# A change to a kernel

A Trainium2 kernel in Tile. Each change is traced through the code before it is run; then its result is given, and at the end why.

## The inputs

From the reference program:

~~~python
D_MODEL = 1024
BATCH = 1
SEQ = 512
DEPTH = 2
GRID_W = 64
CTX_LEN = 256
D_MIX = 2 * D_MODEL
GROUP_W = D_MIX // 4
A_HEAD = 128
A_HEADS = GROUP_W // A_HEAD
A_CHUNK = 32
LB_FLOOR = 1e-30
B_HEADDIM = 64
B_HEADS = GROUP_W // B_HEADDIM
B_GROUPS = 2
B_STATE = 128
B_CONV = 4
XBC_W = GROUP_W + 2 * B_GROUPS * B_STATE
C_BLOCKS = 8
C_BLOCK = GROUP_W // C_BLOCKS
C_CONV = 4
C_POW = 8.0
D_HEAD = 128
D_HEADS = GROUP_W // D_HEAD
ROPE_BASE = 10000.0
SCAN_CHUNK = 64
CONV4_PAD = (2, 1)
D_FF = 2816
FFN_CONV = 3
ALPHA = (2 * DEPTH) ** 0.25
BETA = (8 * DEPTH) ** -0.25
EPS = 1e-6
IN_SPLITS = (GROUP_W,) * 5 + (GROUP_W, XBC_W, 2 * B_HEADS) + (GROUP_W,) * 2 + (GROUP_W,) * 4
D_IN = sum(IN_SPLITS)
kernel_name = "hybrid_hgrn2_ssd_rglru_retention_dit"
~~~

The reference program's inputs, by name, type and shape:

~~~text
x: float32 [1, 512, 1024]
c: float32 [1, 1024]
ctx: float32 [1, 256, 1024]
c_ctx: float32 [1024]
ada_w: float32 [2, 1024, 6144]
ada_b: float32 [2, 6144]
w_in: float32 [2, 1024, 7184]
hgrn_lb_logits: float32 [2, 2, 512]
hgrn_norm_w: float32 [2, 512]
ssm_conv_w: float32 [2, 4, 1024]
ssm_conv_b: float32 [2, 1024]
ssm_dt_bias: float32 [2, 2, 8]
ssm_a_log: float32 [2, 2, 8]
ssm_d: float32 [2, 8]
ssm_norm_w: float32 [2, 512]
lru_conv_w: float32 [2, 4, 512]
lru_conv_b: float32 [2, 512]
lru_wa: float32 [2, 2, 8, 64, 64]
lru_ba: float32 [2, 2, 512]
lru_wi: float32 [2, 2, 8, 64, 64]
lru_bi: float32 [2, 2, 512]
lru_lambda: float32 [2, 2, 512]
ret_decay_logit: float32 [2, 2, 4]
w_out: float32 [2, 2048, 1024]
ln1_g: float32 [2, 1024]
ln1_b: float32 [2, 1024]
ffn_w_in: float32 [2, 1024, 5632]
ffn_conv_w: float32 [2, 3, 2816]
ffn_conv_b: float32 [2, 2816]
ffn_w_out: float32 [2, 2816, 1024]
ln2_g: float32 [2, 1024]
ln2_b: float32 [2, 1024]
~~~

## The kernel

This version passes the check below. Parts that the changes do not touch are left out, as marked.

~~~python
import re
from contextlib import ExitStack, contextmanager, nullcontext
import numpy as np
import concourse.bass as bass
import concourse.tile as tile
from concourse import mybir
from concourse._compat import with_exitstack
F32 = mybir.dt.float32
F32R = mybir.dt.float32r
U8 = mybir.dt.uint8
AF = mybir.ActivationFunctionType
ALU = mybir.AluOpType
D_MODEL = 1024
SEQ = 512
CTX = 256
DEPTH = 2
T = SEQ + CTX
NCH = T // 128
D_FF = 2816
NHID = D_FF // 128
GRID_W = 64
ROPE_BASE = 10000.0
ALPHA = (2 * DEPTH) ** 0.25
EPS = 1e-6
LB_FLOOR = 1e-30
ADD, SUB, MULT, MIN, MAX = ALU.add, ALU.subtract, ALU.mult, ALU.min, ALU.max
# ... lines 27 to 38 stand in the diff
        out.append((name, pos, pos + n))
        pos += n
    return out, pos
SMALL_COLS = [("ln1_g", 8), ("ln1_b", 8), ("ln2_g", 8), ("ln2_b", 8), ("ssm_conv_w", 32), ("ssm_conv_b", 8),
              ("lru_conv_w", 16), ("lru_conv_b", 4), ("lru_ba", 8), ("lru_bi", 8), ("lru_lambda", 8),
              ("ffn_conv_w", 66), ("ffn_conv_b", 22), ("hgrn_lb_logits", 16)]
SMALL_ROWS = [("ret_decay_logit", 8), ("ssm_dt_bias", 16), ("ssm_a_log", 16), ("ssm_d", 8)]
SMALL, SMALL_W = _small_layout()
DIRECT = ["x", "ctx", "ada_w", "ada_b", "w_in", "hgrn_norm_w", "ssm_norm_w", "w_out", "ln1_g", "ln1_b", "ln2_g",
          "ln2_b", "ffn_w_in", "ffn_w_out"]
def host_arrays(inputs):
    out = {n: np.ascontiguousarray(inputs[n]) for n in DIRECT}
    col = lambda a: a.reshape(-1, 128).T
    small = []
    for l in range(DEPTH):
        parts = [col(inputs[n] if n == "hgrn_lb_logits" else inputs[n][l]) for n, _ in SMALL_COLS]
        parts += [np.tile(inputs[n][l].reshape(1, -1), (128, 1)) for n, _ in SMALL_ROWS]
        small.append(np.concatenate(parts, axis=1))
    out["small"] = np.ascontiguousarray(np.stack(small))
# ... lines 58 to 67 left out
class Plan:
    def __init__(self, lives=None):
        self.count = {k: 0 for k in SLOTS}
        self.first = {k: [] for k in SLOTS}
        self.places = None
        self.peak = {}
        if lives is not None:
            self.places = {}
            for kind, spans in lives.items():
                last = [-1] * SLOTS[kind]
                out = []
                for a, b in spans:
                    j = min(range(len(last)), key=lambda i: last[i])
                    assert last[j] < a, f"{kind}: {sum(x >= a for x in last) + 1} tiles live at once"
                    out.append(j)
# ... lines 83 to 85 left out
    def tag(self, kind, nc):
        n = self.count[kind]
        self.count[kind] += 1
        self.first[kind].append(len(nc.cur_bb.bb.instructions))
        return f"{kind}_{n}" if self.places is None else f"{kind}_{self.places[kind][n]}"
    def name(self, kind, name):
        return f"{name}__{kind}{self.count[kind] - 1}"
    def finish(self, nc):
        if self.places is not None:
            return
        last = {}
        for n, i in enumerate(nc.cur_bb.bb.instructions):
            for kind, j in re.findall(r"__([a-z0-9]{2})(\d+)_", str(i)):
# ... lines 99 to 114 left out
SEGS = [(0, 256), (256, 768)]
LAT = [(256, 768)]
# ... lines 117 to 152 left out
def hybrid_backbone_kernel(ctx: ExitStack, tc: tile.TileContext, I: dict, out: bass.AP, plan):
    nc = tc.nc
    V, A, G, PE, SY = nc.vector, nc.scalar, nc.gpsimd, nc.tensor, nc.sync
    HP = tc.high_priority
    con = ctx.enter_context(tc.tile_pool(name="con", bufs=1))
    wrp = ctx.enter_context(tc.tile_pool(name="wrp", bufs=3))
    wsp = ctx.enter_context(tc.tile_pool(name="wsp", bufs=WSP))
    ubp = ctx.enter_context(tc.tile_pool(name="ubp", bufs=4))
    t3p = ctx.enter_context(tc.tile_pool(name="t3p", bufs=1))
    smp = ctx.enter_context(tc.tile_pool(name="smp", bufs=1))
    ppp = ctx.enter_context(tc.tile_pool(name="ppp", bufs=3, space=bass.MemoryType.PSUM))
    pmp = ctx.enter_context(tc.tile_pool(name="pmp", bufs=1, space=bass.MemoryType.PSUM))
    drp = ctx.enter_context(tc.tile_pool(name="drp", bufs=1, space=bass.MemoryType.DRAM))
    pools = dict(t3=t3p, s1=smp, ss=smp, pm=pmp)
    def slot(kind, shape, name, dtype=F32):
        return pools[kind].tile(shape, dtype, tag=plan.tag(kind, nc), name=plan.name(kind, name))
    def t3(name, dtype=F32):
        return slot("t3", [128, T3W], name, dtype)
    def pm(name="pm"):
        return slot("pm", [128, 512], name)
    def pp():
        return ppp.tile([128, 512], F32, tag="pp", name="pp")
    def sm(shape, name):
        n = int(np.prod(shape[1:]))
        t = slot("ss", [128, 32], name) if n <= 32 else slot("s1", [128, 256], name)
        t = t[0:shape[0], :n]
        return t.rearrange("p (a b) -> p a b", b=shape[2]) if len(shape) == 3 else t
    def after(x):
        return tc.issue_after(x.ins) if x is not None else nullcontext()
# ... lines 182 to 184 left out
    SY.dma_start(out=base, in_=I["base"])
# ... lines 186 to 190 left out
    hres = drp.tile([T, D_MODEL], F32, name="hres")
# ... lines 192 to 202 left out
    SY.dma_start(out=craw, in_=I["cond"].rearrange("p (k r) -> p k r", r=2))
# ... lines 204 to 206 left out
    class Weights:
        def __init__(self, parts, kt, gain=None):
# ... lines 209 to 211 left out
            with HP():
                for k0 in range(0, kt, 2 * kpp):
                    k1 = min(kt, k0 + 2 * kpp)
                    raw = wrp.tile([128, 2 * WQ], F32, tag="wr", name="wr")
                    rv = raw[:, :(k1 - k0) * n].rearrange("p (k n) -> p k n", n=n)
                    c0 = 0
                    for p in parts:
                        SY.dma_start(out=rv[:, :, c0:c0 + p.shape[1]],
                                     in_=p[k0 * 128:k1 * 128, :].rearrange("(k p) n -> p k n", p=128))
                        c0 += p.shape[1]
# ... lines 222 to 224 left out
                    for q0 in range(k0, k1, kpp):
                        m = (min(k1, q0 + kpp) - q0) * n
                        hi = wsp.tile([128, WQ], F32R, tag="wh", name="wh")
# ... lines 228 to 231 left out
                        self.t.append((hi, lo))
        def part(self, k, j):
            q = k % self.kpp
            return self.t[k // self.kpp][j][:, q * self.n:(q + 1) * self.n]
        def h(self, k):
            return self.part(k, 0)
        def l(self, k):
            return self.part(k, 1)
    wunit = Weights
    def proj_T(w, u, rng, evac):
        uh, ul = u
        for ct in range(w.n // 128):
            cs = slice(ct * 128, (ct + 1) * 128)
            for t0, t1 in rng:
                ps = pp()
                n = 0
                for k in range(8):
                    for a, b in ((w.l(k), uh), (w.h(k), ul), (w.h(k), uh)):
                        PE.matmul(ps[:, :t1 - t0], a[:, cs], b[k // 4][:, k % 4, t0:t1],
                                  start=n == 0, stop=n == 23)
                        n += 1
# ... lines 253 to 258 stand in the diff
        for c in toks:
            ts = slice(c * 128, (c + 1) * 128)
            ps = pp()
            n = 0
            for k in range(8):
                for a, b in ((ul, w.h(k)), (uh, w.l(k)), (uh, w.h(k))):
                    PE.matmul(ps[:, :nn], a[k // 4][:, k % 4, ts], b, start=n == 0, stop=n == 23)
                    n += 1
            with HP():
                evac(c, ps)
            yield 2.6
    modT = [con.tile([128, 6, 8, 2], F32, name=f"modT{l}") for l in range(DEPTH)]
    def ada_runs(grp):
        runs = []
        for j, (blk, c0) in enumerate(grp):
            if runs and runs[-1][1] == blk and runs[-1][2] + 256 * runs[-1][3] == c0:
                runs[-1][3] += 1
            else:
                runs.append([j, blk, c0, 1])
        return runs
    def ada_bias(l, grp):
        abn = sm([128, 256], "abn")
        for j, (blk, c0) in enumerate(grp):
            b0 = blk * 1024 + c0
            SY.dma_start(out=abn[32 * j:32 * j + 32, :], in_=I["ada_b"][l, b0:b0 + 256][None, :].broadcast_to([32, 256]))
# ... lines 284 to 291 left out
    def adaln(l, groups, bias=None):
        for grp in groups:
            ps = pm("ada")
            runs = ada_runs(grp)
            abn = bias
            for k in range(8):
                if len(runs) == 1:
                    raw = [wrp.tile([128, 2 * WQ], F32, tag="wr", name="wr")]
                else:
                    raw = [t3("adw") for _ in runs]
                for x, (j, blk, c0, n) in enumerate(runs):
                    front["SP"] = SY.dma_start(
                        out=raw[x][:, :n * 256], in_=I["ada_w"][l, k * 128:(k + 1) * 128,
                                                               blk * 1024 + c0:blk * 1024 + c0 + n * 256])
                with HP():
                    for x, (j0, blk, c0, n) in enumerate(runs):
# ... lines 308 to 310 left out
                if abn is None:
# ... lines 312 to 315 left out
            pt = pm("adat")
            for b in range(2):
                front["PE"] = PE.transpose(pt[:, b * 128:(b + 1) * 128], nat[:, b * 128:(b + 1) * 128], ident)
            for j, blk, c0, n in runs:
                k0 = c0 // 128
# ... lines 321 to 323 left out
                if blk in (2, 5):
                    for r in range(2):
                        SY.dma_start(out=gated[l, blk // 3, r, c0:c0 + 256 * n].rearrange("(j n) -> j n", j=n),
# ... lines 327 to 329 left out
    def params(l):
        st = {}
        PT = con.tile([128, SMALL_W], F32, name=f"PT{l}")
        SY.dma_start(out=PT, in_=I["small"][l])
# ... lines 334 to 392 left out
    def make_u(u, c, src, sc, sh):
# ... lines 394 to 396 left out
        for q in range(4):
            pt = pm("ut")
# ... lines 399 to 420 left out
    def projA(l, u, hf, dtr, st):
        st.update(l=l, hf=hf)
        win = I["w_in"][l]
        col = lambda nm: win[:, OFF[nm] + hf * 256:OFF[nm] + hf * 256 + 256]
        f2 = {(h, p): t3(f"f{h}{p}") for h in range(2) for p in range(2)}
        i = [t3(f"i{p}") for p in range(2)]
        def ev_i(c, ps):
            A.copy(v3(i[c // 3][:, :768], 256)[:, c % 3, :], ps[:, :256])
            if dtr is not None:
                A.copy(dtr[:, c, :], ps[:, 256:272])
        parts = [col("a_i")]
        if dtr is not None:
            parts.append(win[:, OFF["b_dt"]:OFF["b_dt"] + 16])
        yield from proj_N(wunit(parts, 8), u, range(6), ev_i)
        for d, nm in ((0, "a_fw"), (1, "a_bw")):
            def ev_f(ct, t0, t1, ps, d=d):
                A.copy(f2[ct, t0 // PW][:, d * PW:(d + 1) * PW], ps[:, :t1 - t0])
            yield from proj_T(wunit([col(nm)], 8), u, FULL2, ev_f)
        q = [t3(f"q{h}") for h in range(2)]
        def ev_q(ct, t0, t1, ps):
            A.copy(q[ct][:, t0:t1], ps[:, :t1 - t0])
        yield from proj_T(wunit([col("a_q")], 8), u, FULL2 if l == 0 else LAT, ev_q)
        st.update(f2=f2, i=i, q=q)
    def state_chain(Sin, d, dlt, dec, nparts=3):
        order = [0, 1, 2, 3, 4, 5] if d == 0 else [1, 0, 5, 4, 3, 2]
        for a, b in zip(order[:-1], order[1:]):
# ... lines 447 to 451 left out
    def prepA(st, prm):
# ... lines 453 to 455 left out
        with HP():
# ... lines 457 to 468 left out
    def mixA_head(st, prm, y, h):
# ... lines 470 to 479 left out
        def scores(p, lev):
            n, N = len(chs[p]), len(chs[p]) * 128
            sc = pm("sc")
# ... lines 483 to 487 left out
            elif lev < 6:
                ks = t3("kl")
                A.copy(ks[:, :N], strided(K[p], chs[p][0] % 3 * 128, [[2 * m, N // (2 * m)], [PW + m, 2], [1, m]]))
            for j, c in enumerate(chs[p]):
                for hs in range(2):
# ... lines 493 to 497 left out
                    elif lev < 6:
# ... lines 499 to 506 left out
            elif lev < 6:
# ... lines 508 to 515 left out
        def begin(p):
# ... lines 517 to 519 left out
            f, fo, _ = tot[p]
# ... lines 521 to 542 left out
        def states(p):
            kt = K[p][:, :768].rearrange("p (d c t) -> p d c t", d=2, c=3)
            ktn = t3("ktn")[:, :768].rearrange("p (d c t) -> p d c t", d=2, c=3)
            for d in range(2):
                pt = pm("ktT")
# ... lines 548 to 550 left out
            for d in range(2):
                last = 5 if d == 0 else 2
                ps = pm("dl")
# ... lines 554 to 572 left out
        for d in range(2):
            Sin.append(v3(t3(f"S{d}")[:, :768], 128))
# ... lines 575 to 579 left out
        for p in range(2):
            n, N = len(chs[p]), len(chs[p]) * 128
            yp = pm("yA")
            for j, c in enumerate(chs[p]):
                s = slice(j * 128, (j + 1) * 128)
                terms = [(sct[p][:, s], v3(i[p][:, :768], 256)[:, c % 3, h * 128:(h + 1) * 128])]
                if c != 0:
                    terms.append((Q[p][:, N + j * 128:N + (j + 1) * 128], Sin[0][:, c, :]))
                if c != 1:
                    terms.append((Q[p][:, j * 128:(j + 1) * 128], Sin[1][:, c, :]))
# ... lines 590 to 593 left out
    def head_stats(yp, n, y, chs, h, center):
        bs = sm([128, 3, 6], "bs")
        mv = sm([128, 3, 2], "mv")
        rs = sm([128, 3], "rs")
        for j in range(n):
            V.bn_stats(bs[:, j, :], yp[:, j * 128:(j + 1) * 128])
            V.bn_aggr(mv[:, j, :], bs[:, j, :])
# ... lines 601 to 614 left out
    def setupD(l, prm):
        st = dict(l=l)
        rope = t3("rope")
        SY.dma_start(out=rope[:, :768], in_=I["rope"])
# ... lines 619 to 621 left out
        SY.dma_start(out=cols, in_=I["ramps"][:, 512:514])
# ... lines 623 to 628 left out
        st.update(rope=rope, wc=wc)
        return st
    def setupDh(l, prm, hf):
        ramps = t3("ramps")
        SY.dma_start(out=ramps[:, :512], in_=I["ramps"][:, 0:512])
# ... lines 634 to 647 left out
    def projD(l, u, hf, stD, st):
        st.update(l=l, hf=hf)
        win = I["w_in"][l]
        col = lambda nm: win[:, OFF[nm] + hf * 256:OFF[nm] + hf * 256 + 256]
# ... lines 652 to 672 left out
        def transposed(nat, chunks, scale):
            outs = []
            for h in range(2):
                o = t3("dT")
                for p in range(2):
                    cc = [c for c in chunks if c // 3 == p]
                    pt = pm("dTp")
# ... lines 680 to 683 left out
                outs.append(o)
# ... lines 685 to 689 left out
        yield from proj_N(wunit([col("d_v")], 8), u, range(6), ev_v)
        kn = [t3(f"kn{p}") for p in range(2)]
        yield from proj_N(wunit([col("d_k")], 8), u, range(6), rope_evac(kn))
        kT = transposed(kn, range(6), 128.0 ** -0.5)
        qn = [t3(f"qn{p}") for p in range(2)]
        yield from proj_N(wunit([col("d_q")], 8), u, qch, rope_evac(qn))
        qT = transposed(qn, qch, 1.0)
        st.update(v=v, kn=kn, kT=kT, qT=qT, qch=qch)
    def statesD(st, stD, h):
# ... lines 699 to 704 left out
        for p in range(2):
            kw = t3("kw")[:, :768].rearrange("p (d c t) -> p d c t", d=2, c=3)
            for d in range(2):
# ... lines 708 to 710 left out
                ps = pm("dlD")
# ... lines 712 to 722 left out
        st["S", h] = Sin
    def mixD_head(st, stD, y, h):
        v, kT, qT, Sin = st["v"], st["kT"][h], st["qT"][h], st["S", h]
        for p in range(2):
# ... lines 727 to 734 left out
            sc = pm("scD")
# ... lines 736 to 741 left out
            yp = pm("yD")
            for j, c in enumerate(chs):
                s = slice(j * 128, (j + 1) * 128)
                terms = [(sct[:, s], v3(v[p][:, :768], 256)[:, c % 3, h * 128:(h + 1) * 128])]
                if c != 0:
                    terms.append((qi[:, s], Sin[0][:, c, :]))
                if c != 1:
                    terms.append((qi[:, N + j * 128:N + (j + 1) * 128], Sin[1][:, c, :]))
# ... lines 750 to 753 left out
    def conv_evac(pads, left):
        gap = left
        def ev(ct, t0, t1, ps):
            o = left + t0 + (gap if t0 >= CTX else 0)
            return A.copy(pads[ct][:, o:o + t1 - t0], ps[:, :t1 - t0])
        return ev
    def pad_tile(name, left, right):
        p = t3(name)
        G.memset(p[:, 0:left], 0.0)
        G.memset(p[:, left + CTX:left + CTX + left], 0.0)
        G.memset(p[:, left + T + left:left + T + left + right], 0.0)
        return p
    def conv(dst, pad, w, b, taps, gap, segs, compact=True):
        if len(segs) == 2:
# ... lines 768 to 772 left out
        for j in range(1, taps):
# ... lines 774 to 777 left out
            else:
                for t0, t1 in segs:
                    g = gap if t0 >= CTX else 0
                    V.scalar_tensor_tensor(out=dst[:, t0:t1], in0=pad[:, t0 + g + j:t1 + g + j], scalar=w(j),
                                           in1=acc[:, t0 + g:t1 + g], op0=MULT, op1=ADD)
    def prepB(l, prm, dtr):
        st = dict(l=l)
# ... lines 785 to 791 left out
        ps = pm("cum")
# ... lines 793 to 807 left out
        pt = pm("peT")
        PE.transpose(pt[:96, :128], pe.rearrange("p c h -> p (c h)"), ident)
        pr = sm([96, 128], "pr")
        V.tensor_copy(pr, pt[:96, :128])
        SY.dma_start(out=rowsd[l], in_=pr)
        st.update(dt=dt, pe=pe, eo=eo, wgt=wgt, etot=etot)
        return st
    def projB(l, u, nm, off, rng, st):
        pads = [pad_tile("pad", 2, 1) for _ in range(2)]
        c0 = OFF[nm] + off
        yield from proj_T(wunit([I["w_in"][l][:, c0:c0 + 256]], 8), u, rng, conv_evac(pads, 2))
        st["pads"] = pads
    def convB(st, prm, ct0, rng, keep):
        t0 = rng[0][0]
        for j in range(2):
            ct = ct0 + j
            o = t3("cvo")
            conv(o, st["pads"][j], lambda t: prm["ssm_conv_w"][:, t * 8 + ct:t * 8 + ct + 1],
                 prm["ssm_conv_b"][:, ct:ct + 1], 4, 2, rng)
# ... lines 827 to 829 left out
            keep.append(o)
            yield 4.0
    def mixB_group(l, g, stB, pB, prm, xT, y):
# ... lines 833 to 836 left out
        for c in range(6):
            s = slice(c * 128, (c + 1) * 128)
            pt = pm("xnT")
# ... lines 840 to 850 left out
        for d in range(2):
            order = [0, 1, 2, 3, 4, 5] if d == 0 else [1, 0, 5, 4, 3, 2]
            for a, b in zip(order[:-1], order[1:]):
# ... lines 854 to 856 left out
                ps = pm("dlB")
# ... lines 858 to 866 left out
        for c in (range(6) if l == 0 else range(2, 6)):
# ... lines 868 to 878 left out
            qk = pm("qkB")
# ... lines 880 to 890 left out
            yp = pm("yB")
            for h in range(4):
                PE.matmul(yp[:, h * 64:(h + 1) * 64], w[:, h, :], xc(c)[:, h * 64:(h + 1) * 64], start=True, stop=True)
            acc = sm([128, 256], "yacc")
            G.tensor_tensor(out=h64(acc), in0=h64(xc(c)),
                            in1=prm["ssd"][:, 4 * g:4 * g + 4, None].to_broadcast([128, 4, 64]), op=MULT)
            yi = pm("yiB")
            for d in range(2):
                if c == d:
                    continue
                PE.matmul(yi[:, d * 256:(d + 1) * 256], CT[:, s], Sin(d, c), start=True, stop=True)
                t = sm([128, 256], "yt")
                V.tensor_tensor(out=h64(t), in0=h64(yi[:, d * 256:(d + 1) * 256]),
                                in1=eo[:, c, hh[d], None].to_broadcast([128, 4, 64]), op=MULT)
                G.tensor_tensor(out=acc, in0=acc, in1=t, op=ADD)
            V.tensor_tensor(out=v3(y[c // 3][:, :768], 256)[:, c % 3, :], in0=yp[:, :256], in1=acc, op=ADD)
            yield 5.0
    def gatesC(l, ct):
        raw, gh, gl = t3("gw")[:, :512], t3("gwh", F32R)[:, :512], t3("gwl", F32R)[:, :512]
# ... lines 910 to 920 stand in the diff
            if t0 == rng[0][0]:
                gel.append(t3("gel"))
            A.copy(gel[-1][:, t0:t1], ps[:, :t1 - t0])
            if t1 == T:
                SY.dma_start(out=gcp[l, 2 * j + ct][:, rng[0][0]:T], in_=gel[-1][:, rng[0][0]:T])
        c0 = OFF["c_g"] + 256 * j
        yield from proj_T(wunit([I["w_in"][l][:, c0:c0 + 256]], 8), u, rng, ev)
    def mixC_gates(l, ct, st, prm, last):
        pad = st["pads"][ct % 2]
        with behind() if l == 0 else nullcontext():
            gh, gl = gatesC(l, ct)
        cx = t3("cx")
        conv(cx, pad, lambda t: prm["lru_conv_w"][:, t * 4 + ct:t * 4 + ct + 1], prm["lru_conv_b"][:, ct:ct + 1],
             4, 2, SEGS)
        ch, cl = t3("cxh", F32R)[:, :T], t3("cxl", F32R)[:, :T]
        hilo(ch, cl, cx[:, :T])
        yield 2.0
        ra, gi = [], []
        for ty, lst, bias in ((1, gi, prm["lru_bi"]), (0, ra, prm["lru_ba"])):
            for d in range(2):
                o = t3("cg")
                i0 = slice((d * 2 + ty) * 128, (d * 2 + ty) * 128 + 128)
                for t0, t1 in FULL2:
                    ps = pm("cgp")
                    for x, (a, b) in enumerate(((gh, cl), (gl, ch), (gh, ch))):
                        PE.matmul(ps[:, :t1 - t0], a[:, i0], b[:, t0:t1], start=x == 0, stop=x == 2)
                    with after(last):
                        sig = A.activation(o[:, t0:t1], ps[:, :t1 - t0], AF.Sigmoid,
                                           bias=bias[:, d * 4 + ct:d * 4 + ct + 1])
                lst.append(o)
# ... lines 951 to 963 left out
    def mixC_tile(l, ct, st, prm):
        cx, ra, gi, aa, sq = st["g", ct]
        hs = []
        for d in range(2):
# ... lines 968 to 984 left out
            hs.append(h)
            yield 6.0
        t0 = 0 if l == 0 else CTX
# ... lines 988 to 991 left out
    def pieces(c0, c1):
        for j, (a, b) in enumerate(PCS):
            lo, hi = max(a, c0), min(b, c1)
# ... lines 995 to 1010 left out
    def bc_rows(srcs, scale=None):
        ts = []
        for j, (a, b) in enumerate(PCS):
# ... lines 1014 to 1018 left out
            if scale is not None:
                V.tensor_scalar(out=t[:, :2 * w], in0=t[:, :2 * w], scalar1=scale, scalar2=None, op0=MULT)
            ts.append(tv)
# ... lines 1022 to 1026 left out
    def out_pass(S, lhs, w, kt, toks, unit, first):
        for c in toks:
# ... lines 1029 to 1035 left out
                    n += 1
            with HP():
                for j, lo, hi in pieces(unit * 512, unit * 512 + 512):
                    src = ps[:, lo - unit * 512:hi - unit * 512]
                    o = S.cols(c, lo, hi)
                    if first:
                        A.copy(o, src)
                    else:
                        V.tensor_tensor(out=o, in0=src, in1=o, op=ADD)
            yield kt * 3 * 512 / 2400.0
    def gate_residual(S, c, gcols, res_src, alpha):
        r = 1 if c < 2 else 0
        for j, lo, hi in pieces(0, 1024):
            o = S.cols(c, lo, hi)
            G.tensor_tensor(out=o, in0=o, in1=gcols(r, lo, hi), op=MULT)
            hr = t3("hr")[:, :hi - lo]
            SY.dma_start(out=hr, in_=res_src(c)[:, lo:hi])
            if alpha != 1.0:
                V.tensor_scalar(out=hr, in0=hr, scalar1=alpha, scalar2=None, op0=MULT)
# ... lines 1055 to 1061 stand in the diff
                gain = [(slice(lo - unit * 512, hi - unit * 512), gcols(0, lo, hi))
                        for j, lo, hi in pieces(unit * 512, unit * 512 + 512)]
            w = wunit([rows[:, unit * 512:(unit + 1) * 512]], kt, gain)
            for c in toks:
                ts = slice(c * 128, (c + 1) * 128)
                r = 1 if c < 2 else 0
                ps = pp()
                n = 0
                for k in range(kt):
                    ah, al = lhs(k)
                    for a, b in ((al, w.h(k)), (ah, w.l(k)), (ah, w.h(k))):
                        PE.matmul(ps, a[:, ts], b, start=n == 0, stop=n == 3 * kt - 1)
                        n += 1
                with HP():
                    if unit == 0:
                        bs[c] = sm([128, 4, 6], "lbs")
                    for j, (lo, hi) in enumerate(LNB):
                        if lo // 512 != unit:
                            continue
                        o = S.cols(c, lo, hi)
                        src = ps[:, lo - unit * 512:hi - unit * 512]
                        if gain is None:
                            t = t3("gtmp")[:, :hi - lo]
                            V.tensor_tensor(out=t, in0=src, in1=gcols(r, lo, hi), op=MULT)
                            (V if j == 3 else G).tensor_tensor(out=o, in0=o, in1=t, op=ADD)
                        else:
                            V.tensor_tensor(out=o, in0=src, in1=o, op=ADD)
                        V.bn_stats(bs[c][:, j, :], o)
                    if unit == 0:
                        continue
                    mv = sm([128, 2], "lmv")
                    V.bn_aggr(mv, bs[c].rearrange("p a b -> p (a b)"))
                    rsqrt(mv[:, 1:2], 1, EPS)
                    if fin is not None:
                        fin(c, mv[:, 0:1], mv[:, 1:2])
                        continue
                    nm = sm([128, 1], "lnm")
                    V.scalar_tensor_tensor(out=nm, in0=mv[:, 0:1], scalar=-1.0, in1=mv[:, 1:2], op0=MULT, op1=MULT)
                    for j, lo, hi in pieces(0, 1024):
# ... lines 1101 to 1107 stand in the diff
            G.tensor_tensor(out=t, in0=S.cols(c, lo, hi), in1=lnc(0, lo, hi), op=MULT)
            G.tensor_tensor(out=t, in0=t, in1=lnc(1, lo, hi), op=ADD)
            SY.dma_start(out=dst[:, lo:hi], in_=t)
    def hilo(dst_h, dst_l, src):
        A.copy(dst_h, src)
        V.tensor_tensor(out=dst_l, in0=src, in1=dst_h.bitcast(F32), op=SUB)
# ... lines 1114 to 1120 stand in the diff
        cur, mcur = None, [None] * len(streams)
        while proj or cur or any(streams) or any(mcur):
            for i, s in enumerate(streams):
                if mcur[i] is None and s and s[0][2] in done:
                    tm[i] = max(tm[i], done[s[0][2]])
                    mcur[i] = s.pop(0)
            if cur is None and proj and (proj[0][2] is None or proj[0][2] in done):
                if proj[0][2] is not None:
                    tp = max(tp, done[proj[0][2]])
                cur = proj.pop(0)
            ready = [i for i in range(len(streams)) if mcur[i] is not None]
            i = min(ready, key=lambda i: tm[i]) if ready else None
            if i is not None and (cur is None or tm[i] <= tp):
                step = next(mcur[i][1], None)
                if step is None:
                    done[mcur[i][0]] = tm[i]
                    mcur[i] = None
                else:
                    tm[i] += step * MIXF
            else:
                step = next(cur[1], None)
                if step is None:
                    done[cur[0]] = tp
# ... lines 1144 to 1151 stand in the diff
    acc = {(ct, j): pp() if (ct, j) != (1, 1) else pm("pp1") for ct in range(2) for j in range(2)}
    grps = [[(1, 512 * h), (1, 512 * h + 256), (0, 512 * h), (0, 512 * h + 256)] for h in range(2)]
    bias = [ada_bias(0, g) for g in grps]
    for h in range(2):
        if h == 0:
            x0 = [t3("x0") for c in range(6)]
            for c in range(6):
                SY.dma_start(out=x0[c][:, :512], in_=x_src(c)[:, h * 512:(h + 1) * 512])
        for _ in adaln(0, [grps[h]], bias[h]):
            pass
        if h == 1:
            x0 = [t3("x0") for c in range(6)]
            for c in range(6):
                SY.dma_start(out=x0[c][:, :512], in_=x_src(c)[:, h * 512:(h + 1) * 512])
        xT = [t3("xT")[:, :T] for k in range(4)]
        for k in range(4):
            for c0, c1 in ((2, 6), (0, 2)):
                pt = pm("xTp")
                for c in range(c0, c1):
                    PE.transpose(pt[:, (c - c0) * 128:(c - c0 + 1) * 128], x0[c][:, k * 128:(k + 1) * 128], ident)
                (A.copy if c0 else V.tensor_copy)(xT[k][:, c0 * 128:c1 * 128], pt[:, :(c1 - c0) * 128])
        if h == 0:
            w = wunit([I["w_in"][0][:, OFF["c_x"]:OFF["c_x"] + 256]], 8)
        for k in range(4):
            with HP():
                for r, (t0, t1) in ((1, (0, CTX)), (0, (CTX, T))):
                    V.tensor_scalar(out=xT[k][:, t0:t1], in0=xT[k][:, t0:t1], scalar1=modT[0][:, 1, 4 * h + k, r:r + 1],
# ... lines 1179 to 1182 left out
            for ct in range(2):
                for j, (t0, t1) in enumerate(SEGS):
                    cs = slice(ct * 128, (ct + 1) * 128)
                    kk = 4 * h + k
                    for n, (a, b) in enumerate(((w.l(kk), hi), (w.h(kk), lo), (w.h(kk), hi))):
                        PE.matmul(acc[ct, j][:, :t1 - t0], a[:, cs], b[:, t0:t1], start=kk == 0 and n == 0,
                                  stop=kk == 7 and n == 2)
    ev = conv_evac(padsC, 2)
    with HP():
        for ct in range(2):
            for j, (t0, t1) in enumerate(SEGS):
                front["ACT"] = ev(ct, t0, t1, acc[ct, j])
    first = list(front.values())
    with behind():
        masks = con.tile([128, 6, 64], U8, name="masks")
        mt = t3("mt")[:, :384]
        SY.dma_start(out=mt, in_=I["masks"])
        V.tensor_copy(masks.rearrange("p j t -> p (j t)"), mt)
        prm = [params(0)]
    def side0():
        prm.append(params(1))
        for k in ("c1", "fl"):
            prm[1][k] = prm[0][k]
        yield
        yield from adaln(0, whole((2, 3, 4, 5)))
    for l in range(DEPTH):
        P = prm[l]
        toks = range(6) if l == 0 else range(2, 6)
        segs = SEGS if l == 0 else LAT
        thirds = [(0, 256), (256, 512), (512, 768)][0 if l == 0 else 1:]
        win, wout = I["w_in"][l], I["w_out"][l]
        X = {}
        def gate_unit(grp, nm, hf):
            nw = None
            if grp == "A":
                nw = sm([128, 256], "nwA")
                SY.dma_start(out=nw, in_=I["hgrn_norm_w"][l][hf * 256:hf * 256 + 256][None, :].broadcast_to([128, 256]))
                V.tensor_scalar(out=nw, in0=nw, scalar1=0.5, scalar2=None, op0=MULT)
            gt = {}
            def ev(c, ps):
# ... lines 1223 to 1229 left out
                if nw is not None:
# ... lines 1231 to 1234 left out
            c0 = OFF[nm] + hf * 256
            for cost in proj_N(wunit([win[:, c0:c0 + 256]], 8), u, toks, ev):
# ... lines 1237 to 1241 left out
        def pA(hf):
            X["A", hf] = {}
            if hf == 0:
                X["dtr"] = con.tile([128, 6, 16], F32, tag="dtr", name=f"dtr{l}")
            yield from projA(l, u, hf, X["dtr"] if hf == 0 else None, X["A", hf])
        def mA(hf):
            y = [t3(f"yA{p}") for p in range(2)]
            yield from prepA(X["A", hf], P)
            for h in range(2):
                yield from mixA_head(X["A", hf], P, y, h)
            spill("A", hf, y)
        def pD(hf):
            if hf == 0:
                X["D"] = setupD(l, P)
            X["D", hf] = {}
            yield from projD(l, u, hf, X["D"], X["D", hf])
        def mD(hf):
            y = [t3(f"yD{p}") for p in range(2)]
            X["D", hf]["dd"] = setupDh(l, P, hf)
            for h in range(2):
                yield from statesD(X["D", hf], X["D"], h)
            for h in range(2):
                yield from mixD_head(X["D", hf], X["D"], y, h)
            spill("D", hf, y)
        segsC = SEGS if l == 0 else LAT
        def pB(nm, off, rng):
            X[nm, off] = {}
            yield from projB(l, u, nm, off, rng, X[nm, off])
        def mBc():
            X["B"] = prepB(l, P, X["dtr"])
            yield 6.0
            X["BT"], X["CT"] = [], []
            yield from convB(X["b_B", 0], P, 4, SEGS, X["BT"])
            yield from convB(X["b_C", 0], P, 6, segsC, X["CT"])
        def mB(g):
            xT = []
            yield from convB(X["b_x", 256 * g], P, 2 * g, SEGS, xT)
            y = [t3(f"yB{p}") for p in range(2)]
# ... lines 1280 to 1290 stand in the diff
        def mC(j):
            for i in range(2):
                X["lastC"] = yield from mixC_gates(l, 2 * j + i, X["C", j], P, X.get("lastC"))
                if j or i:
                    yield from mixC_tile(l, 2 * j + i - 1, X["C", (2 * j + i - 1) // 2], P)
            if j:
                yield from mixC_tile(l, 3, X["C", 1], P)
        gu = {(grp, hf): gate_unit(grp, nm, hf) for grp, nm in (("A", "a_g"), ("D", "d_g"), ("B", "b_z"))
              for hf in range(2)}
        def cat_nat(grp, alloc):
            hl = []
            if grp == "B":
                nwB = t3("nwB")
                SY.dma_start(out=nwB[:, :512], in_=I["ssm_norm_w"][l][None, :].broadcast_to([128, 512]))
            for hf in range(2):
                yy = []
                for p in range(2):
                    cc = [c for c in toks if c // 3 == p]
                    a, b = (cc[0] % 3) * 256, 768
# ... lines 1310 to 1313 left out
                    if grp == "B":
                        n = len(cc)
                        bs = sm([128, 3, 6], "bs")
                        mv = sm([128, 3, 2], "mv")
                        rs = sm([128, 3], "rs")
                        for j, c in enumerate(cc):
                            V.bn_stats(bs[:, j, :], y[:, (c % 3) * 256:(c % 3) * 256 + 256])
                            V.bn_aggr(mv[:, j, :], bs[:, j, :])
# ... lines 1322 to 1328 left out
                    yy.append(y)
                for j in range(2):
                    dh, dl_ = alloc(hf * 2 + j)
                    for p in range(2):
                        cc = [c for c in toks if c // 3 == p]
                        pt = pm("catT")
# ... lines 1335 to 1339 left out
                    hl.append((dh, dl_))
# ... lines 1341 to 1346 left out
        def cat_C(alloc):
            hl = []
            for ct in range(4):
                t0 = toks[0] * 128
                y, g = t3("cy"), t3("cgt")
                SY.dma_start(out=y[:, t0:T], in_=ycp[l, ct][:, t0:T])
                SY.dma_start(out=g[:, t0:T], in_=gcp[l, ct][:, t0:T])
                A.activation(g[:, t0:T], g[:, t0:T], AF.Gelu_apprx_tanh)
                G.tensor_tensor(out=y[:, t0:T], in0=y[:, t0:T], in1=g[:, t0:T], op=MULT)
                dh, dl_ = alloc(ct)
                hilo(dh[:, t0:T], dl_[:, t0:T], y[:, t0:T])
                hl.append((dh, dl_))
            return hl
        S = Rows("S1")
        def pO(grp, row0, alloc, first):
            hl = cat_nat(grp, alloc()) if grp != "C" else cat_C(alloc())
            yield 0.0
            for unit in range(2):
                w = wunit([wout[row0:row0 + 512, unit * 512:(unit + 1) * 512]], 4)
                yield from out_pass(S, lambda k: hl[k], w, 4, toks, unit, first)
        steps = dict(pC0=pC(0), pC1=pC(1), pA0=pA(0), pA1=pA(1), pB0=pB("b_x", 0, SEGS), pBB=pB("b_B", 0, SEGS),
                     pBC=pB("b_C", 0, segsC), pB1=pB("b_x", 256, SEGS), pD0=pD(0), pD1=pD(1), gC0=pCg(0), gC1=pCg(1),
                     OC=pO("C", 1024, lambda: t3_alloc, True), OA=pO("A", 0, ub_alloc, False),
                     OB=pO("B", 512, ub_alloc, False), C0=mC(0), C1=mC(1), A0=mA(0), A1=mA(1), BC=mBc(), B0=mB(0),
                     B1=mB(1), D0=mD(0), D1=mD(1))
# ... lines 1372 to 1381 stand in the diff
        for c in toks:
            gate_residual(S, c, adacols, res_src, ALPHA if l == 0 else 1.0)
        def fold(lg, lb, sc, sh, name):
            fs = con.tile([128, 2, 8, 2], F32, name=name)
            gb = P[lg][:, :, None].to_broadcast([128, 8, 2])
            bb = P[lb][:, :, None].to_broadcast([128, 8, 2])
            V.tensor_tensor(out=fs[:, 0], in0=sc, in1=gb, op=MULT)
            V.tensor_tensor(out=fs[:, 1], in0=sc, in1=bb, op=MULT)
            V.tensor_tensor(out=fs[:, 1], in0=fs[:, 1], in1=sh, op=ADD)
            return fs
        f1 = fold("ln1_g", "ln1_b", modT[l][:, 4], modT[l][:, 3], f"fs1{l}")
        ln1 = bc_rows([I["ln1_g"][l], I["ln1_b"][l]], ALPHA)
        u = new_u()
# ... lines 1395 to 1413 stand in the diff
                f = 2 * pr + j
                gt = t3("gt")
                conv(gt, pads[j], lambda t: P["ffn_conv_w"][:, t * NHID + f:t * NHID + f + 1],
                     P["ffn_conv_b"][:, f:f + 1], 3, 1, segs, compact=False)
                A.activation(gt[:, lo:hi], gt[:, lo:hi], AF.Gelu_apprx_tanh)
                gts.append(gt)
# ... lines 1420 to 1426 stand in the diff
                dh, dl_ = t3_alloc(0)
                hilo_segs(dh, dl_, gts[j])
                hid[2 * pr + j] = (dh, dl_)
        def hilo_segs(dh, dl_, gt):
            for t0, t1 in segs:
                g = 1 if t0 >= CTX else 0
                hilo(dh[:, t0:t1], dl_[:, t0:t1], gt[:, t0 + g:t1 + g])
        def ffn_out(bi):
            blk = blocks[bi]
            kt = len(blk)
            for unit in range(2):
# ... lines 1438 to 1445 stand in the diff
        if l == 0:
            drain(ada1)
        g2cols = bc_rows([gated[l, 1, 0, :], gated[l, 1, 1, :]])
        for c in toks:
            gate_residual(S2, c, g2cols, lambda c: hres[c * 128:(c + 1) * 128, :], 1.0)
        blk = blocks[-1]
        if l < DEPTH - 1:
            f2 = fold("ln2_g", "ln2_b", modT[l + 1][:, 1], modT[l + 1][:, 0], f"fs2{l}")
            ln2 = bc_rows([I["ln2_g"][l], I["ln2_b"][l]], ALPHA)
            u = new_u()
            def pair2(c):
                make_u(u, c, lambda t, b: S2.cols(t, b * 128, (b + 1) * 128), f2[:, 0], f2[:, 1])
            fin2 = None
        else:
            ln2 = bc_rows([I["ln2_g"][l], I["ln2_b"][l]])
            pair2 = None
            def fin2(c, mean, rstd):
                for j, lo, hi in pieces(0, 1024):
                    o = S2.cols(c, lo, hi)
                    if j == 2:
                        nm = sm([128, 1], "lnm")
                        V.scalar_tensor_tensor(out=nm, in0=mean, scalar=-1.0, in1=rstd, op0=MULT, op1=MULT)
                        A.activation(o, o, AF.Identity, bias=nm, scale=rstd)
                        G.tensor_tensor(out=o, in0=o, in1=ln2(0, lo, hi), op=MULT)
                        G.tensor_tensor(out=o, in0=o, in1=ln2(1, lo, hi), op=ADD)
                        SY.dma_start(out=out[0, (c - 2) * 128:(c - 1) * 128, lo:hi], in_=o)
                        continue
                    V.scalar_tensor_tensor(out=o, in0=o, scalar=mean, in1=ln2(0, lo, hi), op0=SUB, op1=MULT)
                    V.scalar_tensor_tensor(out=o, in0=o, scalar=rstd, in1=ln2(1, lo, hi), op0=MULT, op1=ADD)
                    SY.dma_start(out=out[0, (c - 2) * 128:(c - 1) * 128, lo:hi], in_=o)
# ... lines 1476 to 1483 stand in the diff
    from concourse.bass_utils import run_bass_kernel_spmd as _run
    nc = _bacc.Bacc("TRN2", target_bir_lowering=False, num_devices=1)
    arrays, aps = host_arrays({n: np.asarray(a) for n, a in inputs.items()}), {}
    for name, a in arrays.items():
        aps[name] = nc.dram_tensor(f"{name}_dram", a.shape, mybir.dt.from_np(a.dtype), kind="ExternalInput").ap()
    out = nc.dram_tensor("out_dram", (1, SEQ, D_MODEL), F32, kind="ExternalOutput").ap()
    plan = make_plan({n: (a.shape, mybir.dt.from_np(a.dtype)) for n, a in arrays.items()})
    with tile.TileContext(nc, schedule_with_timeline_sim=True) as tc:
        hybrid_backbone_kernel(tc, aps, out, plan)
    r = _run(nc, [{f"{n}_dram": a for n, a in arrays.items()}], core_ids=[0])
    return r.results[0]["out_dram"]
~~~

## The check

Each version is built for the chip and then run in the instruction-level simulator with its race detector on. The run must end, and the outputs must be finite and agree with the reference within bounds. A version can fail by a data race, a semaphore race, a deadlock, NaN or inf, wrong values, a read of memory that it has not written, or a refusal by the build. The simulator fills memory that was never written with NaN and refuses most reads of bytes that still belong to an earlier tile. Tile gives a tile its slot at its first write; tiles of one tag take their slots in the order in which the code first writes them, while other ready work may be reordered; a deadlock over slots is found when the kernel is built. The race detector takes semaphore waits and drains, with what follows from them, as order. Queue order serves between TensorE's matmuls and transposes, except in the row-tile case below; on another engine it does not order a compute instruction's write after an earlier compute instruction's read, whatever the distance. It also counts as data races, when nothing orders them, two engines on one PSUM bank and 32-partition quadrant, reads included; two matmuls from different row tiles of one tiling mode into one bank and quadrant; and two Pool instructions in which different Q7 cores both read or both write the same 16 partitions, the cores being counted from each operand's start partition. A wait on an engine's compute instruction covers its earlier compute instructions. Most reads of SBUF or PSUM bytes last written under another tensor's name are refused, padding included.

## Change 1, to the kernel above

~~~diff
--- before.py
+++ after.py
@@ -27,12 +27,12 @@
 OFF = dict(a_q=0, a_i=512, a_fw=1024, a_bw=1536, a_g=2048, b_z=2560, b_x=3072, b_B=3584, b_C=3840,
            b_dt=4096, c_x=4112, c_g=4624, d_q=5136, d_k=5648, d_v=6160, d_g=6672)
 WQ = 544
-WSP = 7
+WSP = 9
 T3W = 774
 MIXF, PRJF = 1.0, 1.35
 PROJ = "pC0 pC1 pA0 gA0 gA1 pA1 gC0 gC1 pB0 pBB pBC pB1 gB0 gB1 pD0 pD1 gD0 gD1 OC OA OB".split()
 MIX = [s.split() for s in ("C0 C1 A0 A1 BC B0 B1 D0 D1",)]
-SLOTS = dict(t3=32, s1=7, ss=16, pm=5)
+SLOTS = dict(t3=29, s1=7, ss=16, pm=5)
 def _small_layout():
     out, pos = [], 0
     for name, n in SMALL_COLS + SMALL_ROWS:
@@ -253,6 +253,10 @@
                 with HP():
                     evac(ct, t0, t1, ps)
                 yield 24 * max(t1 - t0, 256) / 2400.0
+    def proj_TT(ws, u, rng, evacs):
+        for t0, t1 in rng:
+            for w, evac in zip(ws, evacs):
+                yield from proj_T(w, u, [(t0, t1)], evac)
     def proj_N(w, u, toks, evac):
         uh, ul = u
         nn = w.n
@@ -910,11 +914,14 @@
         SY.dma_start(out=raw, in_=I["lru_w"][l, ct])
         hilo(gh, gl, raw)
         return gh, gl
-    def projC(l, u, j, st):
-        pads = [pad_tile("padC", 2, 1) for _ in range(2)]
-        c0 = OFF["c_x"] + 256 * j
-        yield from proj_T(wunit([I["w_in"][l][:, c0:c0 + 256]], 8), u, [(0, 256), (256, 512), (512, 768)], conv_evac(pads, 2))
-        st["pads"] = pads
+    THIRDS = [(0, 256), (256, 512), (512, 768)]
+    def projC(l, u, js, sts):
+        ws = []
+        for j, st in zip(js, sts):
+            st["pads"] = [pad_tile("padC", 2, 1) for _ in range(2)]
+            c0 = OFF["c_x"] + 256 * j
+            ws.append(wunit([I["w_in"][l][:, c0:c0 + 256]], 8))
+        yield from proj_TT(ws, u, THIRDS, [conv_evac(st["pads"], 2) for st in sts])
     def projCg(l, u, j, gel):
         rng = FULL2 if l == 0 else LAT
         def ev(ct, t0, t1, ps):
@@ -1055,7 +1062,7 @@
             G.tensor_tensor(out=o, in0=o, in1=hr, op=ADD)
     LNB = [(0, 384), (384, 512), (512, 768), (768, 1024)]
     def last_pass(S, lhs, rows, kt, toks, gcols, pair=None, fin=None):
-        bs = {}
+        bs, done = {}, []
         for unit in range(2):
             gain = None
             if toks[0] == 2:
@@ -1101,7 +1108,12 @@
                         o = S.cols(c, lo, hi)
                         A.activation(o, o, AF.Identity, bias=nm, scale=mv[:, 1:2])
                     if c % 2:
-                        pair(c - 1)
+                        if done:
+                            pair(done.pop())
+                        done.append(c - 1)
+        if pair is not None:
+            with HP():
+                pair(done.pop())
     def store_affine(S, c, lnc, dst):
         for j, lo, hi in pieces(0, 1024):
             t = t3("aff")[:, :hi - lo]
@@ -1114,7 +1126,7 @@
     def drain(g):
         for _ in g:
             pass
-    def interleave(proj, streams, side):
+    def interleave(proj, streams, side, side_from):
         proj, streams = list(proj), [list(s) for s in streams]
         done, tp = {}, 0.0
         tm = [0.0] * len(streams)
@@ -1144,8 +1156,9 @@
                     cur = None
                 else:
                     tp += step * PRJF
-                    if tp > 60.0:
+                    if tp > side_from:
                         next(side, None)
+        drain(side)
     x_src = lambda c: (I["ctx"][0, c * 128:(c + 1) * 128, :] if c < 2 else I["x"][0, (c - 2) * 128:(c - 1) * 128, :])
     u = new_u()
     padsC = [pad_tile("padC", 2, 1) for _ in range(2)]
@@ -1280,11 +1293,15 @@
             yield from mixB_group(l, g, X["B"], X, P, xT, y)
             spill("B", g, y)
         def pC(j):
-            X["C", j] = {}
-            if (l, j) == (0, 0):
-                X["C", 0]["pads"] = padsC
-            else:
-                yield from projC(l, u, j, X["C", j])
+            if l == 0:
+                X["C", j] = {}
+                if j == 0:
+                    X["C", 0]["pads"] = padsC
+                else:
+                    yield from projC(l, u, [1], [X["C", 1]])
+            elif j == 0:
+                X["C", 0], X["C", 1] = {}, {}
+                yield from projC(l, u, [0, 1], [X["C", 0], X["C", 1]])
         def pCg(j):
             X.setdefault("gel", [])
             yield from projCg(l, u, j, X["gel"])
@@ -1372,10 +1389,10 @@
         steps.update({f"g{grp}{hf}": g for (grp, hf), g in gu.items()})
         proj = [(n, steps[n], {"OC": "C1", "OA": "A1", "OB": "B1"}.get(n)) for n in PROJ]
         mix = [[(n, steps[n], "p" + n) for n in names] for names in MIX]
-        ada = side0() if l == 0 else iter(())
-        interleave(proj, mix, ada)
         if l == 0:
-            drain(ada)
+            interleave(proj, mix, side0(), 60.0)
+        else:
+            interleave(proj, mix, stores, 25.0)
         X["last"] = cat_nat("D", ub_alloc())
         adacols = bc_rows([gated[l, 0, 0, :], gated[l, 0, 1, :]])
         res_src = x_src if l == 0 else (lambda c: hres[c * 128:(c + 1) * 128, :])
@@ -1395,19 +1412,21 @@
         def pair1(c):
             make_u(u, c, lambda t, b: S.cols(t, b * 128, (b + 1) * 128), f1[:, 0], f1[:, 1])
         last_pass(S, lambda k: X["last"][k], wout[1536:2048, :], 4, toks, adacols, pair1)
-        for c in toks:
-            store_affine(S, c, ln1, hres[c * 128:(c + 1) * 128, :])
         S2 = Rows("S2")
         ada1 = adaln(1, whole(range(6))) if l == 0 else None
         fw_in, fw_out = I["ffn_w_in"][l], I["ffn_w_out"][l]
         blocks = [list(range(max(a, 0), a + 4)) for a in range(NHID % 4 - 4, NHID, 4)]
         hid = {}
-        def ffn_pair(pr):
-            sg = thirds if pr == 0 else segs
-            pads = [pad_tile("padF", 1, 1) for _ in range(2)]
-            for _ in proj_T(wunit([fw_in[:, pr * 256:pr * 256 + 256]], 8), u, sg, conv_evac(pads, 1)):
+        def ffn_gate(prs, rng):
+            ws, out = [], []
+            for pr in prs:
+                out.append([pad_tile("padF", 1, 1) for _ in range(2)])
+                ws.append(wunit([fw_in[:, pr * 256:pr * 256 + 256]], 8))
+            for _ in proj_TT(ws, u, rng, [conv_evac(pads, 1) for pads in out]):
                 if l == 0:
                     next(ada1, None)
+            return out
+        def ffn_up(pr, pads):
             gts = []
             lo, hi = (0, T + 1) if l == 0 else (CTX + 1, T + 1)
             for j in range(2):
@@ -1420,7 +1439,7 @@
             def ev_up(ct, t0, t1, ps):
                 g = 1 if t0 >= CTX else 0
                 V.tensor_tensor(out=gts[ct][:, t0 + g:t1 + g], in0=gts[ct][:, t0 + g:t1 + g], in1=ps[:, :t1 - t0], op=MULT)
-            for _ in proj_T(wunit([fw_in[:, D_FF + pr * 256:D_FF + pr * 256 + 256]], 8), u, sg, ev_up):
+            for _ in proj_T(wunit([fw_in[:, D_FF + pr * 256:D_FF + pr * 256 + 256]], 8), u, segs, ev_up):
                 if l == 0:
                     next(ada1, None)
             for j in range(2):
@@ -1438,8 +1457,16 @@
                 w = wunit([fw_out[blk[0] * 128:(blk[-1] + 1) * 128, unit * 512:(unit + 1) * 512]], kt)
                 drain(out_pass(S2, lambda k: hid[blk[k]], w, kt, toks, unit, bi == 0))
         done = 0
+        pads = {}
         for pr in range(NHID // 2):
-            ffn_pair(pr)
+            if pr == 0:
+                pads[0], pads[1] = ffn_gate([0, 1], thirds)
+            elif pr > 1:
+                pads[pr], = ffn_gate([pr], segs)
+            ffn_up(pr, pads.pop(pr))
+            if pr == 0:
+                for c in toks:
+                    store_affine(S, c, ln1, hres[c * 128:(c + 1) * 128, :])
             while done < len(blocks) - 1 and blocks[done][-1] < 2 * pr:
                 ffn_out(done)
                 done += 1
@@ -1476,8 +1503,7 @@
         last_pass(S2, lambda k: hid[blk[k]], fw_out[blk[0] * 128:(blk[-1] + 1) * 128, :], len(blk), toks, g2cols,
                   pair2, fin2)
         if l < DEPTH - 1:
-            for c in toks:
-                store_affine(S2, c, ln2, hres[c * 128:(c + 1) * 128, :])
+            stores = (store_affine(S2, c, ln2, hres[c * 128:(c + 1) * 128, :]) for c in range(2, 6))
     plan.finish(nc)
 def kernel(**inputs):
     import concourse.bacc as _bacc
~~~

### Trace

**Step 1, the hunks.**
- `WSP` 7→9 and `SLOTS["t3"]` 32→29: the depth of `wsp` and the number of t3 tags.
- `proj_TT`: a new generator, range outermost, several weights per range.
- `projC` takes lists; `THIRDS` is new.
- `last_pass` delays each `pair` by one pair of chunks.
- `interleave` takes `side_from` and drains `side` itself.
- `pC`: in layer 1, `pC(0)` does both halves and `pC(1)` nothing.
- FFN: gate and up are split, pairs 0 and 1 share a gate pass, and the ln1 stores move after `ffn_up(0)`.
- Layer 0's ln2 stores become a generator consumed in layer 1, for chunks 2..5 only.

**Step 2, space.** A `wh` tile is 544*4 = 2176 B. If the left-out `lo` tile has the same size under its own tag, growth is 2*2*2176 = 8704 B. Three t3 slots give back 3*774*4 = 9288 B before padding. The sum falls by at least 584 B, so capacity is not a new question.

**Step 3, weight slots.** Can two `Weights` be live together without a cycle? For n = 256 a part holds two k tiles (544 // 256), so kt = 8 gives 4 (hi, lo) pairs. `proj_TT` needs 8 pairs, since both weights are read until the last range. With 9 slots, tiles 0..7 are held at once. `ffn_up(0)` takes tile 8 freely, and tile 9 waits for tile 0, whose last reader is an earlier gate matmul. In `interleave` only one `cur` generator runs until it ends, and the printed side work (`adaln`) takes `wrp`, not `wsp`. Seven slots would have jammed; nine do not. The `wrp` tiles of `Weights` are consumed in program order by the conversion.

**Step 4, projC.** `conv_evac(st["pads"], 2)` is built per `st`, inside a list comprehension whose argument is evaluated at once, so no late binding mixes the pads. Ranges 0..256, 256..512 and 512..768 write columns 2..257, 260..515 and 516..771. `pad_tile` memsets 0..1, 258..259 and 772. The pad is whole. Widths of 256 fit one PSUM bank.

In layer 1, `pC(0)` fills `X["C",0]` and `X["C",1]`. `pC(1)` contains `yield from`, so it is still a generator; it ends on its first `next`, and `done["pC1"]` is set. `C0` waits for `pC0` and `C1` for `pC1`; both keys exist by then. In layer 0, `pC(0)` uses `padsC` and `pC(1)` calls `projC(l, u, [1], [X["C", 1]])`, the old work.

**Step 5, the delayed pair.** Layer 0 has toks 0..5 and unit 1. At c=1 `done` is empty and gets 0; at c=3 `pair(0)` runs and 2 is added; at c=5 `pair(2)` runs and 4 is added; after the loops `pair(4)` runs. Layer 1, toks 2..5: c=3 adds 2; c=5 runs `pair(2)` and adds 4; the tail runs `pair(4)`. Every chunk of `u` is made after its own `A.activation(o, o, ...)`. With `fin2`, `pair2` is None and `continue` comes before the append, so the tail is skipped. The name `done` is local to `last_pass`, and the other `done` names do not leak in.

**Step 6, the generator of stores.** A generator expression reads `S2`, `ln2` and `hres` only when run. Are they rebound first? Layer 1 consumes it in `interleave(proj, mix, stores, 25.0)`, which ends with `drain(side)`. `S2 = Rows("S2")` and `ln2 = bc_rows(...)` of layer 1 both follow that call. The names still mean layer 0's objects. `store_affine` has no yield, so each `next` does one whole chunk.

Chunks 0 and 1 are no longer stored. Layer 1 reads `hres` through `res_src` and the FFN residual only for toks 2..5. No reader is left without its writer.

**Step 7, hres order.** Layer 0's ln1 stores now come after `ffn_up(0)`, still before `gate_residual(S2, ...)`. The ln2 stores follow those reads, and layer 1's `gate_residual(S, ...)` follows the drain. These are accesses of one pool tile, `hres`, in the right traced order, and Tile's semaphores follow it. The DMA queue alone would not order them, by the Trainium skill's DMA page, but nothing here depends on it.

**Step 8, FFN split.** At pr=0, `ffn_gate([0, 1], thirds)` returns two lists of two pads. Pop 0; at pr=1 nothing is computed and pop 1 uses the stored pads; at pr=2 `pads[pr], = ffn_gate([pr], segs)` unpacks the single list; pr=10 is alike. `out` is shadowed inside `ffn_gate` only.

`ffn_up` now uses `segs` for pr=0: (256, 768) is 512 columns, one bank, and `ev_up` uses g=1 for it. In layer 1 the reads of the pad begin at 257, which the memset wrote. Layer 0 advances `ada1` a different number of times, and `drain(ada1)` finishes it before `modT[1]` is used.

**Step 9, t3 liveness against 29.** The plan asserts `last[j] < a`. Could the longer lives break that? S rows hold 6*1024 floats, about 8 tiles if packed as three-column pieces, and `ln1` about 3. Gate pads for two pairs are 4; `gt` tiles, accumulator and hidden hi/lo tiles about 8; `aff` a few. That is about 24, with S2 first written at pr=1 by `ffn_out(0)`, after the S stores. `Rows` is left out; whether it takes tiles at construction is not printed, though `S = Rows("S1")` before the interleave points to lazy allocation.

In layer 1, pC0 has 3*2*2 = 12 steps of 2.56*1.35 = 3.456. `tp > 25` first holds at step 8, so four stores fall in steps 8..11, before pA0 opens. The live set then is S2 6 (the tiles that hold chunks 2..5), `ln2` 3, four pads and `aff`. The crowded layer 0 mix is not altered; its peak is not printed, so 29 cannot be proved from here.

**Step 10, engines and reads.** No new kind of instruction appears; the G operands of the moved stores are those of the old stores, in SBUF and on all partitions. Matmul groups still start and stop per `pp` tile, one group after another.

**Step 11, weighing.** No wrong index, rebound name or unordered access was found. The riskiest new access is the deferred read of `S2` and `ln2` in layer 1, closed by `drain(side)` before either is rebound. What remains is the t3 assertion at 29, a possible refusal by the build. A pass is expected.

Verdict before the run: it passes the check (chance of passing: 83 in 100).

### Result

The version passed the check. It also gave the right result on a Trainium2 chip.

## Why change 1 passed

A near version deadlocked:

~~~text
DeadlockException: Deadlock detected!
Tile padF__t3584_11021 (needed by I-11022, InstMemset from kernel.py::766) is waiting for a slot of tag 't3_20' of pool 't3p' (bufs=1); all of that tag's slots are held by S1__t3448_8557.
Tile padF__t3593_11359 (needed by I-11360, InstMemset from kernel.py::766) is waiting for a slot of tag 't3_1' of pool 't3p' (bufs=1); all of that tag's slots are held by padF__t3539_10023.
[cut]
~~~

From that version to this one:

~~~diff
--- before.py
+++ after.py
@@ -28,10 +28,10 @@
            b_dt=4096, c_x=4112, c_g=4624, d_q=5136, d_k=5648, d_v=6160, d_g=6672)
 WQ = 544
-WSP = 7
+WSP = 9
 T3W = 774
 MIXF, PRJF = 1.0, 1.35
 PROJ = "pC0 pC1 pA0 gA0 gA1 pA1 gC0 gC1 pB0 pBB pBC pB1 gB0 gB1 pD0 pD1 gD0 gD1 OC OA OB".split()
 MIX = [s.split() for s in ("C0 C1 A0 A1 BC B0 B1 D0 D1",)]
-SLOTS = dict(t3=32, s1=7, ss=16, pm=5)
+SLOTS = dict(t3=29, s1=7, ss=16, pm=5)
 def _small_layout():
     out, pos = [], 0
~~~

The change most easily breaks at its joint passes: `ffn_gate([0, 1], thirds)` and, in layer 1, `projC(l, u, [0, 1], ...)`. `proj_TT` runs ranges outermost, so both weights stay in use until the last range. By `WQ = 544` and n = 256 a tile holds two 128-row k blocks, so kt = 8 takes four tiles per weight and eight `wh` tiles for the two. `WSP = 9` holds all eight.

With `WSP = 7` the eighth tile would need the first one's slot. Its last reader is a last-range matmul of weight 0, behind weight 1's first-range groups. Those need the eighth tile to finish, and over three ranges (layer 0's `ffn_gate`, layer 1's `projC`) the three `pp` slots do not let enough later groups open to get round them. The cycle closes.

The near version, with seven, deadlocked. Its printed lines name only t3 tags: `padF` waits for a slot held by `S1`, and another for one held by `padF`. This is likely the backlog: pads wait for the conv behind the stuck gate pass, and `S1` for the stores now after `ffn_up(0)`. The `wsp` line is not printed. The smaller t3 count cannot be the cure for a t3 shortage; it pays for the slots: 9288 B against 8704 B if `lo` matches `hi`. The deciding rule, a slot per live tile, comes from the code; the build's printed lines show it only for t3 tags, and the two differing lines point to `WSP`.

The trace in hindsight. Step 3 decided it: eight tiles live, "Seven slots would have jammed; nine do not", which the near version's deadlock bears out. Step 8 is false in "Layer 0 advances `ada1` a different number of times": over pairs 0 and 1 the old code advances it 12 + 8 = 20 times, the new one 12 + 4 + 4 = 20. Step 11 names the deferred `S2` read as the riskiest access; the near run points instead to the weight depth. The pass settles the doubt of step 9 whether 29 t3 slots suffice. Steps 2 and 9 rested partly on left-out lines: the `lo` tile and `Rows`.

To carry over. When a loop is turned so that several weights serve each range, count the weight tiles held until the last range against the pool's depth. A deadlock report may then name another pool's tiles that are only queued behind it.
